# A change to a kernel

A Trainium2 kernel in raw Bass. Each change is traced through the code before it is run; then its result is given, and at the end why.

## The inputs

From the reference program:

~~~python
D_MODEL = 2048
BATCH = 1
SEQ = 512
DEPTH = 1
NSA_HEADS = 16
NSA_GROUPS = 4
NSA_HPG = NSA_HEADS // NSA_GROUPS
NSA_DIM = 64
NSA_WIDTH = NSA_HEADS * NSA_DIM
KV_WIDTH = NSA_GROUPS * NSA_DIM
N_KV_STREAMS = 6
CMP_BLOCK = 32
CMP_STRIDE = 16
CMP_HIDDEN = 256
SEL_BLOCK = 64
SEL_TOPK = 16
WINDOW = 512
QUERY_BLOCK = 128
SGU_GROUPS = 8
SGU_GROUP_DIM = 128
SGU_WIDTH = SGU_GROUPS * SGU_GROUP_DIM
SGU_CHUNK = 128
N_BRANCHES = 2
MEM_TOKENS = 256
MEM_HEADS = 4
MEM_DIM = 128
MEM_WIDTH = MEM_HEADS * MEM_DIM
FFN_HIDDEN = (8 * D_MODEL + 3 * 256 - 1) // (3 * 256) * 256
NORM_EPS = 1e-6
MASK_VALUE = -1e30
FORCED_SCORE = 1e6
IN_SPLITS = (NSA_WIDTH, N_KV_STREAMS * KV_WIDTH, NSA_HEADS * 3, SGU_WIDTH, SGU_WIDTH, N_BRANCHES * D_MODEL)
IN_WIDTH = sum(IN_SPLITS)
kernel_name = "hybrid_nsa_sgu_gated_block"
~~~

The reference program's inputs, by name, type and shape:

~~~text
x: float32 [1, 512, 2048]
mem: float32 [1, 256, 2048]
norm_mix_g: float32 [1, 2048]
w_in: float32 [1, 2048, 8752]
cmp_pe_k: float32 [1, 32, 64]
cmp_k_w1: float32 [1, 2048, 256]
cmp_k_b1: float32 [1, 256]
cmp_k_w2: float32 [1, 256, 64]
cmp_pe_v: float32 [1, 32, 64]
cmp_v_w1: float32 [1, 2048, 256]
cmp_v_b1: float32 [1, 256]
cmp_v_w2: float32 [1, 256, 64]
sgu_ln_g: float32 [1, 1024]
sgu_ln_b: float32 [1, 1024]
sgu_ws: float32 [1, 8, 128, 128]
sgu_b: float32 [1, 8, 128]
w_proj_a: float32 [1, 1024, 2048]
w_proj_b: float32 [1, 1024, 2048]
w_mix_out: float32 [1, 2048, 2048]
norm_cross_g: float32 [1, 2048]
norm_mem_g: float32 [1, 2048]
w_mq: float32 [1, 2048, 512]
w_mkv: float32 [1, 2048, 1024]
w_mo: float32 [1, 512, 2048]
norm_ffn_g: float32 [1, 2048]
w_ffn_in: float32 [1, 2048, 11264]
w_ffn_out: float32 [1, 5632, 2048]
norm_final_g: float32 [2048]
~~~

## The kernel

This version passes the check below. Parts that the changes do not touch are left out, as marked.

~~~python
import concourse.bass as bass
from concourse import mybir
from contextlib import ExitStack
F32 = mybir.dt.float32
F32R = mybir.dt.float32r
BF16 = mybir.dt.bfloat16
ACT = mybir.ActivationFunctionType
ALU = mybir.AluOpType
AX = mybir.AxisListType
P = 128
T = 512
TC = T // P
D = 2048
DK = D // P
MEM = 256
MC = MEM // P
HEADS, GROUPS, HD = 16, 4, 64
# ... lines 18 to 23 left out
FF = (8 * D + 3 * 256 - 1) // (3 * 256) * 256
FK = FF // P
PLAIN = 3
PAIRS = FK - PLAIN
HK, HT = DK // 2, T // 2
# ... lines 29 to 34 left out
KIB = 1024
# ... lines 36 to 53 left out
        self.first = prev is None
# ... lines 55 to 62 left out
    def at(self, p):
        return p // 2, p % 2
# ... lines 65 to 69 left out
NCP = 32
CMP, SEL, WIN = range(3)
# ... lines 72 to 109 left out
    at, left, spent = [], list(range(tiles)), 0
# ... lines 111 to 138 left out
def natural(p):
    return p % 2 == 1 or p == PAIRS - 1
def build(nc, x, mem, norm_mix_g, w_in, cmp_pe_k, cmp_k_w1, cmp_k_b1, cmp_k_w2, cmp_pe_v, cmp_v_w1,
# ... lines 142 to 146 left out
    with ExitStack() as ctx:
        def sem(name):
            return ctx.enter_context(nc.semaphore(name))
        base = (nc.sbuf_base + 63) // 64 * 64
        A = base + 32 * KIB
        B = A + 64 * KIB
        B2 = B + 32 * KIB
        C = B + 64 * KIB
        K = C + 40 * KIB
        def at(name, shape, dt, offset):
            return nc.alloc_sbuf_tensor_at(name, shape, dt, offset=offset)
# ... lines 158 to 193 left out
        oa_lo = at("oa_lo", [P, 8, T], F32R, B2 + 16 * KIB)
# ... lines 195 to 206 left out
        pb = at("pb", [P, 2, T], F32, C + 12 * KIB)
        gate_in = at("gate_in", [P, 2, 2, T], F32, C + 16 * KIB)
        merged = at("merged", [P, 2, T], F32, C + 24 * KIB)
        xt = at("xt", [P, DK, T], F32, B)
        x_cols = at("x_cols", [P, 2, TC, P], F32, C)
        sq = at("sq", [P, 2, T], F32, C + 4 * KIB)
        tok_hi = at("tok_hi", [P, DK, T], F32R, B2)
        tok_lo = at("tok_lo", [P, DK, T], F32R, C + 8 * KIB)
        mo_hi = at("mo_hi", [P, MH, T], F32R, A)
        mo_lo = at("mo_lo", [P, MH, T], F32R, A + 8 * KIB)
        mk_t = at("mk_t", [P, MH, MEM], F32, A + 16 * KIB)
        mv_rows = at("mv_rows", [P, MC, 512], F32, A + 20 * KIB)
        mq_t = at("mq_t", [P, MH, T], F32, A + 24 * KIB)
        m_prob = at("m_prob", [P, 3, MEM], F32, A + 32 * KIB)
# ... lines 221 to 227 left out
        raw_f = [at("raw_f0", [P, 2, 2, HK * P], F32, A), at("raw_f1", [P, 2, 2, HK * P], F32, base)]
        wf_hi = [at(f"wf_hi{i}", [P, HK, P], F32R, o) for i, o in enumerate((base + 16 * KIB, A + 16 * KIB, base + 20 * KIB))]
        wf_lo = [at(f"wf_lo{i}", [P, HK, P], F32R, o) for i, o in enumerate((base + 24 * KIB, A + 20 * KIB, base + 28 * KIB))]
        t_at = [(A + (24 + 8 * k) * KIB, A + (28 + 8 * k) * KIB) for k in range(5)] + \
               [(B + 4 * k * KIB, B + (16 + 4 * k) * KIB) for k in range(3)]
# ... lines 233 to 243 stand in the diff
        h_lo = at("h_lo", [P, 4, HT], F32R, C + 4 * KIB)
        h_sum = spare_lo[:, 0:4, HT:T]
        hs_lo, hs_hi = tok_lo[:, 0:4, HT:T], tok_lo[:, 4:8, HT:T]
        tail = (nc.sbuf_usable_end - 3 * KIB) // 64 * 64
        h_hi = at("h_hi", [P, 3, HT], F32R, tail)
        acc = at("acc", [P, TC, D], F32, B2)
# ... lines 250 to 256 left out
        h_first = [tok_hi[:, 0:8].rearrange("p (a b) t -> p a b t", b=4)[:, :, 2:4, 0:HT]] + \
                  [tok_lo[:, 4 * i:4 * i + 4, 0:HT].rearrange("p (m w) t -> p m w t", w=2) for i in range(2)] + \
                  [at(f"h_first{j}", [P, 2, 2, HT], F32R, A + (4 * j - 12) * KIB)[:] for j in range(3, 7)]
# ... lines 260 to 283 left out
        ffn_rms_bc = const("ffn_rms_bc", [P, T])
# ... lines 285 to 298 left out
        bank = [banks[:, b] for b in range(8)]
# ... lines 300 to 422 left out
        t_summed = sem("t_summed")
        t_hi_done = sem("t_hi_done")
        t_lo_done = sem("t_lo_done")
        f_landed = [sem("f_landed0"), sem("f_landed1")]
        sums_done = sem("sums_done")
        f_hi = sem("f_hi")
        f_lo = sem("f_lo")
        f_unit = sem("f_unit")
        p_kept = sem("p_kept")
        joined = sem("joined")
        z_silu = sem("z_silu")
        z_done = sem("z_done")
        blocks_kept, sums_kept = sem("blocks_kept"), sem("sums_kept")
        plain_back = sem("plain_back")
        h_landed = [sem(f"h_landed{i}") for i in range(4)]
        s1_copied = sem("s1_copied")
        s1_added = sem("s1_added")
# ... lines 440 to 444 left out
        block = ctx.enter_context(nc.Block())
        def wait(eng, s, value):
            if not isinstance(value, int) or value > 0:
                eng.wait_ge(s, value)
# ... lines 449 to 468 left out
            return (PH["mk"] if p < 4 else PH["mv"],) + PH["mk"].at(p % 4)
        UNITS = 7 * PAIRS
# ... lines 471 to 480 stand in the diff
        REST_AT = {7: 0, 8: 1, 9: 2, 10: 3}
        F0_ITEMS = 8 * PLAIN
        GRAN0 = [UNITS + sum(7 * OUT_H[c] // 2 for c, _ in OUT_RUNS[:cb]) for cb in range(len(OUT_RUNS) + 1)]
        GRANULES = [(cb, j, q) for cb, (c, _) in enumerate(OUT_RUNS) for j in range(7) for q in range(OUT_H[c] // 2)]
        def halves_of(cb):
            return OUT_H[OUT_RUNS[cb][0]] // 2
        def granule(cb, j, q=0):
            return GRAN0[cb] + j * halves_of(cb) + q
        def unit_end(cb, j):
            return granule(cb, j) + halves_of(cb)
# ... lines 491 to 506 stand in the diff
        W_LANDED = {}
        count = [*PH["end"].landed0, landed_pair(PAIRS - 1), landed_pair(PAIRS - 2)]
        for k, (cb, what) in enumerate(W_ORDER):
            before = count[k % 4]
            count[k % 4] += 16 * loads(cb)
            W_LANDED[cb, what] = k % 4, before, count[k % 4]
        def w_raw(cb, what):
            if cb == 0:
                return wo_first[what]
            return wo_raw[(4 * (cb - 1) + what) % 6][:, 0:2 * halves_of(cb)]
        def w_sum(tile, cb):
            return tile[:, 4 - 2 * halves_of(cb):4]
        W_FREE = {G0: 4, G1: 5, U0: 4, U1: 6}
# ... lines 520 to 546 left out
        fi_v = w_ffn_in[0].rearrange("(k p) n -> p k n", p=P)
# ... lines 548 to 551 left out
        def _(sp):
# ... lines 553 to 622 left out
            def blocks_out(n):
                sp.wait_ge(t_hi_done, HK + 2 * n + 1)
                sp.dma_start(h_dram[4:7, :, n, 0].rearrange("j p t -> p j t"), h_hi[:].bitcast(F32)).then_inc(blocks_kept, 16)
                sp.wait_ge(t_lo_done, HK + 2 * n + 1)
                sp.dma_start(h_dram[4:7, :, n, 1].rearrange("j p t -> p j t"), h_lo[:, 1:4].bitcast(F32)).then_inc(blocks_kept, 16)
            def sums_out(n):
                sp.wait_ge(t_hi_done, HK + 2 * n + 2)
                sp.dma_start(h_dram[0:4, :, n, 0].rearrange("j p t -> p j t"), hs_hi.bitcast(F32)).then_inc(sums_kept, 16)
                sp.wait_ge(t_lo_done, HK + 2 * n + 2)
                sp.dma_start(h_dram[0:4, :, n, 1].rearrange("j p t -> p j t"), hs_lo.bitcast(F32)).then_inc(sums_kept, 16)
            for p in range(PAIRS):
                if p == 1:
                    sp.wait_ge(split_done, PH["f0"].end())
                if p >= 2:
                    sp.wait_ge(f_lo, 7 * (p - 1))
# ... lines 638 to 643 stand in the diff
                    sums_out((p - 4) // 2)
            def weights_in(cb, what):
                c, b = OUT_RUNS[cb]
                f = 2 * OF * b + OF * W_COL[what]
                k, before, _ = W_LANDED[cb, what]
                if cb > 0:
                    q = 4 * (cb - 1) + what
                    if q >= 6:
                        old, kind = divmod(q - 6, 4)
                        sp.wait_ge(f_lo, unit_end(old + 1, W_FREE[kind]))
                    wait(sp, w_landed[k], before)
                for k0, k1, m in weight_rows(c):
                    n = hidden_tile(m, W_HALF[what])
                    sp.dma_start(w_raw(cb, what)[:, k0:k1], fo_v[:, n:n + 2 * (k1 - k0) - 1:2, f:f + OF]).then_inc(w_landed[k], 16)
            def s1_in(cb):
                c, b = OUT_RUNS[cb]
                f = 2 * OF * b + OF
                if cb > 0:
                    sp.wait_ge(f_lo, unit_end(cb - 1, 1))
                    sp.wait_ge(sums_done, w_sum_at(cb - 1, 2, halves_of(cb - 1) - 1))
                for k0, k1, m in weight_rows(c):
                    n = hidden_tile(m, 0)
                    sp.dma_start(w_sum(wo_s1, cb)[:, k0:k1], fo_v[:, n:n + 2 * (k1 - k0) - 1:2, f:f + OF]).then_inc(s1_copied, 16)
            def blocks_in(c, j):
                if c > 1 or c == 1 and j < 4:
                    sp.wait_ge(f_unit, unit_end(2 * c - 1, FREE_FIRST[j] if c == 1 else j))
                wait(sp, h_landed[j % 4], H_BEFORE[c, j])
                m0, dst = OUT_M0[c], h_full[j][:] if c else h_first[j]
                if (c, j) == (0, 0):
                    for m in range(OUT_H[0]):
                        sp.dma_start(dst[:, m].bitcast(F32), h_dram[BLOCK_OF[j], :, m]).then_inc(h_landed[0], 16)
                    return
                sp.dma_start(dst.bitcast(F32), h_dram[BLOCK_OF[j], :, m0:m0 + OUT_H[c]]).then_inc(h_landed[j % 4], 16)
            def plain_in(n, tile, swapped):
                for half in range(2):
                    at = 2 * (1 - swapped) + (1 - half if swapped else half)
                    sp.dma_start(h_rows[:, at], ff_dram[tile * P:(tile + 1) * P, half * HT:(half + 1) * HT]).then_inc(plain_back, 16)
            sp.wait_ge(f_lo, 7 * (PAIRS - 1))
            weights_in(0, G0)
            weights_in(0, U0)
            weights_in(0, U1)
            weights_in(0, G1)
            sp.wait_ge(f_unit, 7 * (PAIRS - 1) + 1)
            for j in range(3):
                blocks_in(0, j)
# ... lines 689 to 701 stand in the diff
            for cb, (c, b) in enumerate(OUT_RUNS):
                def next_blocks(j):
                    if b == 1 and c + 1 < len(OUT_H) and (c > 0 or j < 4):
                        blocks_in(c + 1, j)
                if cb == 1:
                    sp.wait_ge(blocks_kept, 32 * (PAIRS // 2))
                    plain_in(0, PLAIN - 1, True)
                if cb == 3:
                    blocks_out(PAIRS // 2)
# ... lines 711 to 714 left out
                if cb == 5:
                    blocks_out(PAIRS // 2 + 1)
                    sums_out(PAIRS // 2 + 1)
                if cb == 6:
                    sp.wait_ge(blocks_kept, 32 * (FK // 2))
                    sp.wait_ge(sums_kept, 32 * (FK // 2))
# ... lines 721 to 750 left out
        def _(pe):
# ... lines 752 to 763 left out
            def group(ph, i, u, hi, lo, n=T, m=P, extra=None, ready=None, low=None, free=None):
# ... lines 765 to 769 left out
                dst = bank[b][0:m, 0:n]
# ... lines 771 to 820 left out
            def first(i):
# ... lines 822 to 942 left out
            def token_rows(n):
                i, u = ph.at(n)
                b, k0 = divmod(n, 4)
                for q in range(4):
                    k = 4 * k0 + q
                    pe.wait_ge(split_done, ph.quarter(i, u) + q + 1)
                    for c in range(TC):
                        dst, rows = bank[4 * b + c][:], slice(c * P, (c + 1) * P)
# ... lines 951 to 976 left out
            def sgu_u(i):
                for u in range(2):
                    first = isinstance(i, int) and u == 0
# ... lines 980 to 986 left out
            def ab(i):
                for u in range(2):
                    for a, (h, l) in enumerate(((oa_hi, oa_lo), (ob_hi, ob_lo))):
                        wait(pe, banks_read, ph.group(i, u) + a - 1)
                        dst = bank[(ph.group0 + a) % 2][:]
# ... lines 992 to 1039 left out
            for step in range(M_STEPS):
# ... lines 1041 to 1059 left out
                first = qi == 0
# ... lines 1061 to 1086 left out
            for n in range(2 * PLAIN):
                i, u = ph.at(n)
                dst = bank[(ph.group0 + n) % 2][:]
                pe.wait_ge(banks_read, ph.group0 + n - 1)
                for q in range(4):
                    if n == 0:
                        pe.wait_ge(xg_lo, DK + 4 * q + 4)
                    quarter(ph, i, u, q, dst, *tok, q == 0, q == 3, 4 * q)
                    if n == 0 and q == 2:
                        pe.wait_ge(summed, 2 * DK)
                        for c in range(TC):
# ... lines 1098 to 1136 stand in the diff
                pe.wait_ge(*read_at(cb - 1, 5))
                wait(pe, rest_added, 2 * k + th)
                for t in range(2):
# ... lines 1140 to 1142 left out
            for g, (cb, j, q) in enumerate(GRANULES, UNITS):
                c, b = OUT_RUNS[cb]
                pe.wait_ge(f_lo, g + 1)
# ... lines 1146 to 1148 left out
                    pe.wait_ge(*(read_at(cb, 1) if j == 3 else read_at(cb - 1, 5 if j == 5 else 3)))
                if q == 0 and j in (2, 4, 6):
                    pe.wait_ge(*read_at(cb, j - 2))
# ... lines 1152 to 1158 stand in the diff
                    pe.wait_ge(rest_added, 2 * REST_AT[cb] + 2)
                h = (h_full if c else h_first)[j]
                for k in range(2):
                    for t in range(2):
                        dst = bank[bank_of(cb, j) + t]
                        hi, lo = (h[:, 2 * q + k, w, t * P:(t + 1) * P] for w in range(2))
                        last = k == 1 and q == halves_of(cb) - 1
                        pe.matmul(dst, hi, wo_hi[g % 3][:, k], start=STARTS[j] and q == 0 and k == 0, stop=False, skip_group_check=True)
                        pe.matmul(dst, lo, wo_hi[g % 3][:, k], start=False, stop=False, skip_group_check=True)
                        mm = pe.matmul(dst, hi, wo_lo[g % 3][:, k], start=False, stop=last, skip_group_check=True)
                mm.then_inc(f_unit, 1)
        @block.vector
        def _(dve):
            def split(ph, i, u, width=P, quarters=None):
                s = ph.slot(u)
                for q in quarters or range(ph.nq):
# ... lines 1175 to 1178 left out
                    src = raw[:, s, 4 * q:4 * q + 4, 0:width]
                    dve.tensor_copy(w_hi[:, q, :, 0:width], src).then_inc(hi_done, 1)
                    dve.wait_ge(hi_done, n + 1)
                    dve.tensor_tensor(w_lo[:, q, :, 0:width], src, w_hi[:, q, :, 0:width].bitcast(F32), ALU.subtract).then_inc(split_done, 1)
# ... lines 1183 to 1193 left out
            def low(ph, i, u, q):
# ... lines 1195 to 1197 left out
                dve.tensor_tensor(w_lo[:, q], raw[:, s, 4 * q:4 * q + 4], w_hi[:, q].bitcast(F32), ALU.subtract).then_inc(split_done, 1)
# ... lines 1199 to 1244 left out
            def key_low(n):
                i, u = divmod(n, 2)
                src = bank[(PH["k"].group0 + n) % 2]
# ... lines 1248 to 1281 left out
            def query_low(hu):
                j, pr, qi = HALVES[hu]
                for e in range(2):
                    rows = slice(e * HD, (e + 1) * HD)
# ... lines 1286 to 1434 left out
            def square_sum(n):
                dve.wait_ge(squared, DK + n + 1)
                dve.wait_ge(summed, DK + n)
                dve.tensor_tensor(sumsq[:], sumsq[:], mo_sq[:, n % 2], ALU.add).then_inc(summed, 1)
            ph = PH["mo"]
            dve.wait_ge(sumsq_zero, 2)
            for n in range(DK):
                dve.wait_ge(quarters_done, ph.quarter0 + n + 1)
                dve.tensor_tensor(xt[:, n], xt[:, n], bank[MO_BANKS[n] if n < 4 else (ph.group0 + n) % 2][:], ALU.add).then_inc(banks_read, 1)
# ... lines 1444 to 1455 left out
            def token_sums(k):
# ... lines 1457 to 1465 left out
                dve.tensor_scalar(t[:, 2], a[:, HT:T], gk, None, ALU.mult).then_inc(t_summed, 1)
                dve.wait_ge(t_summed, 5 * k + 1)
                dve.scalar_tensor_tensor(out=t[:, 0], in0=a[:, 0:HT], scalar=gk, in1=t[:, 2], op0=ALU.mult, op1=ALU.subtract).then_inc(t_summed, 1)
                dve.wait_ge(t_summed, 5 * k + 2)
                dve.scalar_tensor_tensor(out=t[:, 1], in0=b[:, HT:T], scalar=gh, in1=t[:, 0], op0=ALU.mult, op1=ALU.add).then_inc(t_summed, 1)
                dve.scalar_tensor_tensor(out=t[:, 2], in0=b[:, HT:T], scalar=gh, in1=t[:, 2], op0=ALU.mult, op1=ALU.subtract).then_inc(t_summed, 1)
                dve.wait_ge(t_summed, 5 * k + 4)
                dve.scalar_tensor_tensor(out=t[:, 3], in0=b[:, 0:HT], scalar=gh, in1=t[:, 1], op0=ALU.mult, op1=ALU.subtract).then_inc(t_summed, 1)
            def token_low(k):
                dve.wait_ge(t_hi_done, k + 1)
# ... lines 1476 to 1499 stand in the diff
                n, q = divmod(item, 4)
                low(PH["f0"], *PH["f0"].at(n), q)
                if item == 8:
                    inverse(1, ffn_rms_bc)
                    dve.wait_ge(norm_root, 3)
                    dve.reciprocal(rstd[:], ss[:]).then_inc(norm_inv, 1)
                if item % 8 == 0 or item == F0_ITEMS - 1:
# ... lines 1507 to 1509 left out
                    dve.tensor_tensor(gated[:], ffn_rms_bc[:], bank[PH["f0"].group(i, 0) % 2][:], ALU.mult).then_inc(banks_read, 1)
                if item - 1 in T_AT:
                    token_low(T_AT[item - 1])
# ... lines 1513 to 1522 stand in the diff
            def out_source(cb, j, q):
                if j == 1:
# ... lines 1525 to 1527 left out
                return w_raw(cb, {0: G0, 4: U0, 5: G1, 6: U1}[j])[:, 2 * q:2 * q + 2]
            def out_low(g):
                dve.wait_ge(f_hi, g + 1)
                dve.tensor_tensor(wo_lo[g % 3][:], out_source(*GRANULES[g - UNITS]), wo_hi[g % 3][:].bitcast(F32), ALU.subtract).then_inc(f_lo, 1)
            def landed(cb, what):
                k, _, value = W_LANDED[cb, what]
                dve.wait_ge(w_landed[k], value)
# ... lines 1535 to 1541 stand in the diff
                    dve.wait_ge(sums_done, w_sum_at(cb, 1, 0))
                else:
                    dve.wait_ge(s1_added, s1_at(cb))
                landed(cb, G0)
                dve.wait_ge(f_lo, unit_end(cb - 1, 3) if cb else UNITS)
                dve.tensor_tensor(out_source(cb, 2, q), out_source(cb, 1, q), out_source(cb, 0, q), ALU.subtract).then_inc(sums_done, 1)
            def out_sum4(cb, q):
                landed(cb, G1)
                dve.wait_ge(f_lo, granule(cb, 2, q) + 1)
                dve.tensor_tensor(out_source(cb, 3, q), out_source(cb, 2, q), out_source(cb, 5, q), ALU.subtract).then_inc(sums_done, 1)
            def out_sum3(cb, q):
                landed(cb, U0)
                dve.tensor_tensor(out_source(cb, 4, q), out_source(cb, 0, q), out_source(cb, 4, q), ALU.subtract).then_inc(sums_done, 1)
            def blocks_low(n):
                dve.wait_ge(t_hi_done, HK + 2 * n + 1)
                dve.wait_ge(t_summed, 5 * HK + 3 * n + 3)
                dve.tensor_tensor(h_lo[:, 1:4], h_rows[:, 1:4], h_hi[:].bitcast(F32), ALU.subtract).then_inc(t_lo_done, 1)
            def block_sums_low(n):
                dve.wait_ge(t_hi_done, HK + 2 * n + 2)
                dve.tensor_tensor(hs_lo, h_sum, hs_hi.bitcast(F32), ALU.subtract).then_inc(t_lo_done, 1)
            def evacuate(cb, j):
                b = bank_of(cb, j)
                dve.wait_ge(f_unit, unit_end(cb, j))
                if j in (3, 4, 5):
                    dve.wait_ge(*read_at(cb, {3: 2, 4: 1, 5: 0}[j]))
                if cb >= 2:
                    dve.wait_ge(*read_at(cb - 2, j))
# ... lines 1569 to 1627 stand in the diff
                dve.wait_ge(x_turned, DK + 2 * k + th + 1)
                dve.wait_ge(*read_at(cb, 3 if th else 1))
                for t in range(2):
                    a = dve.scalar_tensor_tensor(out=acc[:, 2 * th + t, f:f + OF], in0=bank[6 + t], scalar=ss[:, 2 * th + t:2 * th + t + 1],
                                                 in1=acc[:, 2 * th + t, f:f + OF], op0=ALU.mult, op1=ALU.add)
                a.then_inc(rest_added, 1)
            def finish_scale(th):
                dve.wait_ge(squared, 2 * DK + 4 + 4 * (2 - th))
                dve.tensor_reduce(ss[:, 2 * th:2 * th + 2], y_part[:, 2 * th:2 * th + 2], AX.X, ALU.add).then_inc(summed, 1)
# ... lines 1637 to 1640 left out
                dve.tensor_tensor(y_scale[:, 2 * th:2 * th + 2], y_scale[:, 2 * th:2 * th + 2], rstd[:, 2 * th:2 * th + 2], ALU.mult).then_inc(rstd_done, 1)
            def finish_rows(c, th):
                dve.wait_ge(rstd_done, 1 + 2 * (2 - th))
                dve.wait_ge(final_g_landed, 16)
                dve.scalar_tensor_tensor(out=acc[:, c], in0=acc[:, c], scalar=y_scale[:, c:c + 1], in1=final_g_bc[:],
                                         op0=ALU.mult, op1=ALU.mult).then_inc(y_done, 1)
# ... lines 1647 to 1693 left out
        def _(act):
# ... lines 1695 to 1787 left out
            def cmp_streams(i):
                for u in range(2):
                    src = result(ph, i, u)
# ... lines 1791 to 1807 left out
            for n in range(4):
                i, u = divmod(n, 2)
                src = result(ph, i, u)
# ... lines 1811 to 1825 left out
            for n in range(4):
                i, u = divmod(n, 2)
                src = result(ph, i, u)
# ... lines 1829 to 1846 left out
            def exps(step):
# ... lines 1848 to 1855 left out
                for e, b in kinds:
                    n = NCP if b == CMP else (qi + 1) * P
                    own = 3 * e + b
                    dst = prob_c[:, hu % 2, e * NCP:(e + 1) * NCP] if b == CMP else prob[:, hu % 2, 2 * (b - 1) + e, 0:n]
# ... lines 1860 to 1918 left out
            def sgu_u(i):
                for u in range(2):
# ... lines 1921 to 1926 left out
                    src = result(ph, i, u)
# ... lines 1928 to 1942 left out
            def ab(i):
                for u in range(2):
                    n = i * 2 + u
                    src = result(ph, i, u, 0, 2)
# ... lines 1947 to 1950 left out
                    src = result(ph, i, u, 1, 4)
# ... lines 1952 to 1957 left out
            def wo(i):
                for u in range(2):
# ... lines 1960 to 1963 left out
                    act.activation(tok_hi[:, ds(n, 1), :], xt[:, ds(n, 1), :], ACT.Copy, scale=cols[:, ds(n + G_CROSS, 1)]).then_inc(xg_hi, 1)
# ... lines 1965 to 1985 left out
            def gained(n):
                act.wait_ge(banks_read, ph.group0 + n + 1)
                act.activation(tok_hi[:, n], xt[:, n], ACT.Copy, scale=cols[:, n + G_FFN:n + G_FFN + 1]).then_inc(xg_hi, 1)
# ... lines 1989 to 1992 left out
            for n in range(DK):
                p, q = divmod(n + 4, 4)
# ... lines 1995 to 2000 left out
            gained(DK - 1)
            def token_high(k):
# ... lines 2003 to 2015 stand in the diff
                act.wait_ge(banks_read, PH["f0"].group(i, 0) + 1)
                act.activation(gated[:], gated[:], ACT.Silu).then_inc(gate_silu, 1)
            def plain_up(i):
                src = result(PH["f0"], i, 1)
                wait(act, ff_done, i)
                act.activation(up[:], src[:], ACT.Copy).then_inc(banks_read, 1)
# ... lines 2022 to 2024 left out
            for item in range(4, F0_ITEMS):
                n, q = divmod(item, 4)
                high(PH["f0"], *PH["f0"].at(n), q)
                if item == 7:
                    root(1, ffn_rms_bc)
# ... lines 2030 to 2045 left out
            def blocks_high(n):
                act.wait_ge(z_done, min(2 * n + 2, PAIRS))
                wait(act, blocks_kept, 32 * n)
                act.activation(h_hi[:], h_rows[:, 1:4], ACT.Copy).then_inc(t_hi_done, 1)
            def block_sums_high(n):
                act.wait_ge(t_summed, 5 * HK + 3 * n + 3)
                wait(act, sums_kept, 32 * n)
                act.activation(hs_hi, h_sum, ACT.Copy).then_inc(t_hi_done, 1)
            def out_high(g):
                cb, j, q = GRANULES[g - UNITS]
                if j == 1:
                    if cb < 2:
                        act.wait_ge(sums_done, w_sum_at(cb, 1, 0))
                    else:
                        act.wait_ge(s1_added, s1_at(cb))
                    src = w_sum(wo_s1, cb)
                elif j in (2, 3):
                    act.wait_ge(sums_done, w_sum_at(cb, j, q))
                    src = w_sum(wo_s2, cb)
                else:
                    what = {0: G0, 4: U0, 5: G1, 6: U1}[j]
                    if j == 4:
                        act.wait_ge(sums_done, w_sum_at(cb, j, q))
                    k, _, value = W_LANDED[cb, what]
                    act.wait_ge(w_landed[k], value)
                    src = w_raw(cb, what)
                act.wait_ge(f_unit, g - 2)
                act.activation(wo_hi[g % 3][:], src[:, 2 * q:2 * q + 2], ACT.Copy).then_inc(f_hi, 1)
            def keep(cb, j):
                b = bank_of(cb, j)
                act.wait_ge(f_unit, unit_end(cb, j))
# ... lines 2077 to 2085 left out
            for p in range(PAIRS):
                r = p % 2
                def ahead(j):
                    g = 7 * p + j + 2
                    if g == 2:
                        act.wait_ge(quarters_done, PH["f0"].end())
                    if g < UNITS:
# ... lines 2093 to 2122 stand in the diff
                if q == 0 and j > 0 and cb < 2 and j - 1 in BY_ACT:
                    keep(cb, j - 1)
                if q == 0 and j == 0 and cb in (1, 2):
                    keep(cb - 1, 6)
                if UNITS < g < GRAN0[-1] - 2:
# ... lines 2128 to 2155 left out
        def _(pool):
# ... lines 2157 to 2176 left out
            for s in range(2):
                for g in range(GROUPS):
                    src = kv_src[:, s, g].rearrange("p (n k a) -> p a k n", k=8, a=2)[:, 0]
# ... lines 2180 to 2226 left out
            def ab(i):
                for u in range(2):
# ... lines 2229 to 2236 left out
                    pool.tensor_tensor(act_lo[:, ds(n, 1), :], merged[:, u], act_hi[:, ds(n, 1), :].bitcast(F32), ALU.subtract).then_inc(merge_lo_done, 1)
# ... lines 2238 to 2241 left out
            def total(buf, sqr, n):
                pool.wait_ge(squared, n + 1)
                wait(pool, summed, n)
                pool.tensor_tensor(buf[:], buf[:], sqr, ALU.add).then_inc(summed, 1)
# ... lines 2246 to 2253 left out
            for i in range(PLAIN):
# ... lines 2255 to 2257 left out
                pool.tensor_tensor(ff[:], gated[:], up[:], ALU.mult).then_inc(ff_done, 1)
            def add_rows(cb):
                c, b = OUT_RUNS[cb]
                f = 2 * OF * b + OF
                pool.wait_ge(s1_copied, s1_at(cb))
                for k0, k1, m in weight_rows(c):
                    n = hidden_tile(m, 1)
                    pool.dma_start(w_sum(wo_s1, cb)[:, k0:k1], fo_v[:, n:n + 2 * (k1 - k0) - 1:2, f:f + OF], accum_op=ALU.add).then_inc(s1_added, 16)
            def block_sums(n):
                wait(pool, sums_kept, 32 * n)
                at = 5 * HK + 3 * n
                pool.tensor_tensor(h_sum[:, 0:2], h_rows[:, 1:4:2], h_rows[:, 0:1].broadcast_to([P, 2, HT]), ALU.subtract).then_inc(t_summed, 1)
                pool.wait_ge(t_summed, at + 1)
                pool.tensor_tensor(h_sum[:, 2], h_rows[:, 3], h_sum[:, 0], ALU.add).then_inc(t_summed, 1)
                pool.wait_ge(t_summed, at + 2)
                pool.tensor_tensor(h_sum[:, 3], h_rows[:, 2], h_sum[:, 2], ALU.subtract).then_inc(t_summed, 1)
            for p in range(PAIRS):
                n = p // 2
# ... lines 2276 to 2289 stand in the diff
                    pool.wait_ge(plain_back, 32 if cb == 3 else 96)
                    block_sums(PAIRS // 2 + cb // 2 - 1)
# ... lines 2292 to 2314 left out
~~~

## The check

Each version is built for the chip and then run in the instruction-level simulator with its race detector on. The run must end, and the outputs must be finite and agree with the reference within bounds. A version can fail by a data race, a semaphore race, a deadlock, NaN or inf, wrong values, a read of memory that it has not written, or a refusal by the build. The simulator fills memory that was never written with NaN and refuses most reads of bytes that still belong to an earlier tile.

## Change 1, to the kernel above

~~~diff
--- before.py
+++ after.py
@@ -233,11 +233,14 @@
         t_hi = [at(f"t_hi{k}", [P, 4, HT], F32R, t_at[k][0]) for k in range(HK)]
         t_lo = [at(f"t_lo{k}", [P, 4, HT], F32R, t_at[k][1]) for k in range(HK)]
         t_sum = [at(f"t_sum{k}", [P, 4, HT], F32, t_at[k][1]) for k in range(HK)]
+        t_hl = [at(f"t_hl{k}", [P, 2, (t_at[k][1] - t_at[k][0]) // 4], F32R, t_at[k][0]) for k in range(HK)]
+        tok_hl = at("tok_hl", [P, 2, 10 * KIB], F32R, B2 - 8 * KIB)
         s1 = at("s1", [P, HK * P], F32, B + 12 * KIB)
         s2 = at("s2", [P, HK * P], F32, B + 28 * KIB)
         spare_hi = at("spare_hi", [P, HK, T], F32, B2)
         spare_lo = at("spare_lo", [P, HK, T], F32, C + 8 * KIB)
-        p1, p5, u2, u3 = ([spare_hi[:, 2 * j + r, HT:T] for r in range(2)] for j in range(4))
+        corners = spare_hi[:, 0:4, HT:T].rearrange("p (c h) t -> p c h t", h=2)
+        p5 = spare_hi[:, 4:6, HT:T]
         z = at("z", [P, T], F32, C)
         z_up = at("z_up", [P, T], F32, C + 2 * KIB)
         h_rows = at("h_rows", [P, 4, HT], F32, C + 4 * KIB)
@@ -471,10 +474,10 @@
         def landed_pair(p):
             return 32 * (p // 2 + 1)
         def sum_at(j, p):
-            if j == 4:
-                return 4 * p + (5 if p + 1 < PAIRS else 4)
-            return j if p == 0 else 4 * p + (0, 2, 3)[j - 1]
-        U2, U3, C22, Z0, C21, C12, Z1 = range(1, 8)
+            if j < 3:
+                return j if p == 0 else 3 * p + 2
+            return 3 * p + (4 if j == 3 else 3)
+        C11, D22, C22, D12, JOIN, ZED, C21 = range(1, 8)
         def join_at(what, p):
             return 7 * p + what
         T_AT = {4 + 2 * k: k for k in range(HK)}
@@ -491,16 +494,16 @@
         SUM_ORDER = {1: 1, 2: 2, 4: 3, 3: 4}
         def w_sum_at(cb, j, q):
             if cb < 2:
-                return 4 * PAIRS + 4 * cb + SUM_ORDER[j]
-            return 4 * PAIRS + 8 + sum(3 * halves_of(k) for k in range(2, cb)) + (j - 2) * halves_of(cb) + q + 1
+                return 3 * PAIRS + 1 + 4 * cb + SUM_ORDER[j]
+            return 3 * PAIRS + 1 + 8 + sum(3 * halves_of(k) for k in range(2, cb)) + (j - 2) * halves_of(cb) + q + 1
         def loads(cb):
             return len(weight_rows(OUT_RUNS[cb][0]))
         def s1_at(cb):
-            return 16 * sum(loads(k) for k in range(2, cb + 1))
+            return 16 * (PAIRS - 1) + 16 * sum(loads(k) for k in range(2, cb + 1))
         G0, G1, U0, U1 = range(4)
         W_COL = (0, 0, 1, 1)
         W_HALF = (0, 1, 0, 1)
-        W_ORDER = [(0, G0), (0, U0), (0, U1), (0, G1), (1, U0), (1, U1), (1, G0), (1, G1), (2, G0), (2, G1)]
+        W_ORDER = [(0, G0), (0, U0), (0, U1), (0, G1), (2, G0), (2, G1), (1, U0), (1, U1), (1, G0), (1, G1)]
         for cb in range(1, len(OUT_RUNS) - 1):
             W_ORDER += [(cb + 1, G1)] * (cb > 1) + [(cb + 1, U0)] + [(cb + 2, G0)] * (cb + 2 < len(OUT_RUNS)) + [(cb + 1, U1)]
         w_landed = [raw_landed[0], raw_landed[1], f_landed[0], f_landed[1]]
@@ -638,6 +641,9 @@
                 for a in range(2):
                     col = a * FF + (PLAIN + p) * P
                     sp.dma_start(raw_f[p % 2][:, a].rearrange("p h (k n) -> p (h k) n", n=P), fi_v[:, :, col:col + P]).then_inc(f_landed[p % 2], 16)
+                if p > 0:
+                    sp.wait_ge(f_lo, 7 * (p - 1) + 2)
+                    sp.dma_start(s1[:].rearrange("p (k n) -> p k n", n=P), fi_v[:, 0:HK, FF + (PLAIN + p) * P:FF + (PLAIN + p + 1) * P]).then_inc(s1_copied, 16)
                 if p >= 3 and p % 2 == 1:
                     blocks_out((p - 3) // 2)
                 if p >= 4 and p % 2 == 0:
@@ -689,13 +695,13 @@
             sp.wait_ge(f_lo, UNITS)
             for j in range(3, 7):
                 blocks_in(0, j)
+            blocks_out(PAIRS // 2 - 1)
             sp.wait_ge(f_unit, UNITS - 1)
+            weights_in(2, G0)
+            weights_in(2, G1)
+            sp.wait_ge(f_unit, UNITS)
             for what in (U0, U1, G0, G1):
                 weights_in(1, what)
-            blocks_out(PAIRS // 2 - 1)
-            sp.wait_ge(f_unit, UNITS)
-            weights_in(2, G0)
-            weights_in(2, G1)
             sums_out(PAIRS // 2 - 1)
             for j in range(4, 7):
                 blocks_in(1, j)
@@ -1098,39 +1104,39 @@
                             pe.matmul(bank[5][:, c:c + 1], sumsq[:, c * P:(c + 1) * P], ones[:, 0:1], start=True, stop=True)
                         norm_total(sumsq, 2 * DK)
             pe.wait_ge(norm_root, 3)
-            def unit(p, j, dst, start, hi, lo):
-                g = 7 * p + j
+            def unit(p, pos, dst, start, both):
+                g = 7 * p + pos
                 pe.wait_ge(f_lo, g + 1)
                 w_h, w_l = wf_hi[g % 3], wf_lo[g % 3]
                 for k in range(HK):
                     last = k == HK - 1
-                    pe.matmul(dst, w_h[:, k], hi(k), start=start and k == 0, stop=False, skip_group_check=True)
-                    pe.matmul(dst, w_h[:, k], lo(k), start=False, stop=False, skip_group_check=True)
-                    mm = pe.matmul(dst, w_l[:, k], hi(k), start=False, stop=last, skip_group_check=True)
+                    pe.matmul(dst, w_h[:, k], both(k), start=start and k == 0, stop=False, skip_group_check=True)
+                    mm = pe.matmul(dst[:, 0], w_l[:, k], both(k)[:, 0], start=False, stop=last, skip_group_check=True)
                 mm.then_inc(f_unit, 1)
             def turned_sum(x):
-                return (lambda k: t_hi[k][:, x]), (lambda k: t_lo[k][:, x])
+                return lambda k: t_hl[k][:, :, x * HT:(x + 1) * HT]
             def token(half, rows):
-                return (lambda k: tok_hi[:, half * HK + k, rows * HT:(rows + 1) * HT]), (lambda k: tok_lo[:, half * HK + k, rows * HT:(rows + 1) * HT])
+                first = 2 * KIB + half * HK * T + rows * HT
+                return lambda k: tok_hl[:, :, first + k * T:first + k * T + HT]
             for p in range(PAIRS):
                 r = p % 2
-                bx, by, bz = (bank[2 * m + r][:, 0:HT] for m in (1, 2, 3))
-                wait(pe, joined, join_at(Z0, p - 2))
-                unit(p, 0, bz, True, *token(0, 0))
+                bx, by, bz = (bank[2 * m + r].rearrange("p (h t) -> p h t", h=2) for m in (1, 2, 3))
+                wait(pe, joined, join_at(C21, p - 2))
+                unit(p, 0, bx, True, token(0, 0))
                 if p == 0:
                     pe.wait_ge(t_lo_done, HK)
-                wait(pe, joined, join_at(C21, p - 2))
-                unit(p, 1, bx, True, *turned_sum(1))
-                wait(pe, joined, join_at(C12, p - 2))
-                unit(p, 2, by, True, *turned_sum(0))
-                pe.wait_ge(joined, join_at(U2, p))
-                unit(p, 3, bx, False, *turned_sum(2))
-                pe.wait_ge(p_kept, 2 * p + 1)
-                unit(p, 4, bz, False, *token(1, 0))
-                pe.wait_ge(joined, join_at(U3, p))
-                unit(p, 5, bx, False, *turned_sum(3))
-                pe.wait_ge(p_kept, 2 * p + 2)
-                unit(p, 6, by, False, *token(1, 1))
+                wait(pe, joined, join_at(D12, p - 2))
+                unit(p, 1, by, True, turned_sum(0))
+                pe.wait_ge(p_kept, 3 * p + 1)
+                unit(p, 2, bx, False, turned_sum(1))
+                wait(pe, joined, join_at(C11, p - 2))
+                unit(p, 3, bz, True, token(1, 0))
+                pe.wait_ge(p_kept, 3 * p + 3)
+                unit(p, 4, bx, False, turned_sum(2))
+                pe.wait_ge(p_kept, 3 * p + 2)
+                unit(p, 5, by, False, token(1, 1))
+                pe.wait_ge(joined, join_at(D22, p))
+                unit(p, 6, bx, False, turned_sum(3))
             def turn_rest(cb, th):
                 k = REST_AT[cb]
                 pe.wait_ge(rest_landed, 16 * (k + 1))
@@ -1152,7 +1158,9 @@
                 if q == 0 and j == 0 and cb > 1:
                     pe.wait_ge(*read_at(cb - 2, 6))
                 if (cb, j) == (0, 1):
-                    pe.wait_ge(joined, join_at(C12, PAIRS - 1))
+                    pe.wait_ge(joined, join_at(D12, PAIRS - 1))
+                if (cb, j) == (1, 0):
+                    pe.wait_ge(joined, join_at(C21, PAIRS - 1))
                 if cb in REST_AT and q == 0 and j in (2, 4):
                     turn_rest(cb, j // 2 - 1)
                 if cb in REST_AT and q == 0 and j == 5:
@@ -1476,24 +1484,26 @@
                 dve.tensor_tensor(t_lo[k][:], t_sum[k][:], t_hi[k][:].bitcast(F32), ALU.subtract).then_inc(t_lo_done, 1)
             def block(p, row, col):
                 return raw_f[p % 2][:, row, col]
-            def sum1(p):
-                wait(dve, f_lo, 7 * (p - 1) + 3)
+            def sum1():
+                dve.wait_ge(f_landed[0], landed_pair(0))
+                dve.tensor_tensor(s1[:], block(0, 1, 0), block(0, 1, 1), ALU.add).then_inc(sums_done, 1)
+            def sum2(p):
+                wait(dve, f_lo, 7 * p - 1)
                 dve.wait_ge(f_landed[p % 2], landed_pair(p))
-                dve.tensor_tensor(s1[:], block(p, 1, 0), block(p, 1, 1), ALU.add).then_inc(sums_done, 1)
-            def sum2(p):
-                wait(dve, f_lo, 7 * p)
-                dve.wait_ge(sums_done, sum_at(1, p))
+                if p == 0:
+                    dve.wait_ge(sums_done, sum_at(1, 0))
+                else:
+                    dve.wait_ge(s1_added, 16 * p)
                 dve.tensor_tensor(s2[:], s1[:], block(p, 0, 0), ALU.subtract).then_inc(sums_done, 1)
             def sum3(p):
-                dve.wait_ge(sums_done, sum_at(1, p))
                 dve.tensor_tensor(block(p, 1, 0), block(p, 0, 0), block(p, 1, 0), ALU.subtract).then_inc(sums_done, 1)
             def sum4(p):
-                dve.wait_ge(f_lo, 7 * p + 2)
+                dve.wait_ge(f_lo, 7 * p + 3)
                 dve.wait_ge(sums_done, sum_at(2, p))
                 dve.tensor_tensor(s2[:], s2[:], block(p, 0, 1), ALU.subtract).then_inc(sums_done, 1)
             def unit_low(g):
-                p, j = divmod(g, 7)
-                src = (block(p, 0, 0), s2[:], s1[:], block(p, 1, 0), block(p, 0, 1), block(p, 1, 1), s2[:])[j]
+                p, pos = divmod(g, 7)
+                src = (block(p, 0, 0), s1[:], s2[:], block(p, 0, 1), block(p, 1, 0), s2[:], block(p, 1, 1))[pos]
                 dve.wait_ge(f_hi, g + 1)
                 dve.tensor_tensor(wf_lo[g % 3][:].rearrange("p k n -> p (k n)"), src, wf_hi[g % 3][:].rearrange("p k n -> p (k n)").bitcast(F32), ALU.subtract).then_inc(f_lo, 1)
             for item in range(4, F0_ITEMS):
@@ -1513,10 +1523,9 @@
                 if item in T_AT:
                     token_sums(T_AT[item])
                 if item == F0_ITEMS - 3:
-                    sum1(0)
+                    sum1()
                 if item == F0_ITEMS - 2:
                     sum2(0)
-                    sum3(0)
                 if item == F0_ITEMS - 1:
                     unit_low(0)
             unit_low(1)
@@ -1535,7 +1544,7 @@
             def out_sum1(cb):
                 landed(cb, U0)
                 landed(cb, U1)
-                dve.wait_ge(f_lo, unit_end(0, 1) if cb else 7 * (PAIRS - 1) + 3)
+                dve.wait_ge(f_lo, unit_end(0, 1) if cb else 7 * (PAIRS - 1) + 2)
                 dve.tensor_tensor(out_source(cb, 1, 0), out_source(cb, 4, 0), out_source(cb, 6, 0), ALU.add).then_inc(sums_done, 1)
             def out_sum2(cb, q):
                 if cb < 2:
@@ -1569,59 +1578,74 @@
                 if cb in REST_AT and j >= 4:
                     dve.wait_ge(rest_added, 2 * REST_AT[cb] + 2)
                 dve.tensor_tensor(acc_at(cb, j), acc_at(cb, j), banks[:, b:b + 2], EVAC[j][2]).then_inc(banks_read, 1)
+            def block_sums(n):
+                dve.wait_ge(z_done, 2 * n + 2)
+                wait(dve, sums_kept, 32 * n)
+                at = 5 * HK + 3 * n
+                dve.tensor_tensor(h_sum[:, 0:2], h_rows[:, 1:4:2], h_rows[:, 0:1].broadcast_to([P, 2, HT]), ALU.subtract).then_inc(t_summed, 1)
+                dve.wait_ge(t_summed, at + 1)
+                dve.tensor_tensor(h_sum[:, 2], h_rows[:, 3], h_sum[:, 0], ALU.add).then_inc(t_summed, 1)
+                dve.wait_ge(t_summed, at + 2)
+                dve.tensor_tensor(h_sum[:, 3], h_rows[:, 2], h_sum[:, 2], ALU.subtract).then_inc(t_summed, 1)
+            def c21(p):
+                bx = bank[2 + p % 2]
+                dve.wait_ge(f_unit, 7 * p + 7)
+                dve.tensor_reduce(z_up[:, 0:HT] if natural(p) else z_up[:, HT:T], bx.rearrange("p (h t) -> p t h", h=2), AX.X, ALU.add).then_inc(joined, 1)
             for p in range(PAIRS):
                 r = p % 2
-                bx, by, bz = (bank[2 * m + r][:, 0:HT] for m in (1, 2, 3))
-                def ahead(j):
-                    g = 7 * p + j + 2
+                bx, by, bz = (bank[2 * m + r].rearrange("p (h t) -> p h t", h=2) for m in (1, 2, 3))
+                first, second = (0, 1) if natural(p) else (1, 0)
+                p1, u2 = corners[:, first], corners[:, second]
+                def ahead(pos):
+                    g = 7 * p + pos + 2
                     if g < UNITS:
                         unit_low(g)
                     else:
                         out_low(g)
+                if p > 0:
+                    c21(p - 1)
                 ahead(0)
+                sum4(p)
+                ahead(1)
+                sum3(p)
+                ahead(2)
                 if p >= 3 and p % 2 == 1:
                     block_sums_low((p - 3) // 2)
-                ahead(1)
-                dve.wait_ge(p_kept, 2 * p + 1)
-                dve.wait_ge(f_unit, 7 * p + 2)
-                dve.tensor_tensor(u2[r], p1[r], bx, ALU.add).then_inc(joined, 1)
-                if p + 1 < PAIRS:
-                    sum1(p + 1)
-                ahead(2)
-                sum4(p)
                 ahead(3)
+                if p >= 2 and p % 2 == 0:
+                    block_sums(p // 2 - 1)
+                dve.wait_ge(p_kept, 3 * p + 1)
                 dve.wait_ge(f_unit, 7 * p + 4)
-                dve.tensor_tensor(u3[r], p1[r], bx, ALU.add).then_inc(joined, 1)
-                dve.wait_ge(joined, join_at(U3, p))
-                dve.wait_ge(p_kept, 2 * p + 2)
+                dve.tensor_tensor(p1, p1, bz, ALU.add).then_inc(joined, 1)
+                ahead(4)
+                if p >= 2 and p % 2 == 0:
+                    blocks_low(p // 2 - 1)
+                dve.wait_ge(p_kept, 3 * p + 2)
+                dve.wait_ge(f_unit, 7 * p + 5)
+                dve.tensor_tensor(p5, bx, p5, ALU.subtract).then_inc(joined, 1)
+                dve.wait_ge(joined, join_at(D22, p))
                 if p == 0:
                     dve.wait_ge(ff_done, PLAIN)
                 wait(dve, z_done, p)
-                first, second = (slice(0, HT), slice(HT, T)) if natural(p) else (slice(HT, T), slice(0, HT))
-                dve.tensor_tensor(z_up[:, second], u3[r], p5[r], ALU.subtract).then_inc(joined, 1)
-                ahead(4)
-                if p >= 2 and p % 2 == 0:
-                    blocks_low(p // 2 - 1)
-                dve.wait_ge(f_unit, 7 * p + 5)
-                dve.tensor_tensor(z[:, first], ffn_rms_bc[:, 0:HT], bz, ALU.mult).then_inc(joined, 1)
+                dve.tensor_tensor(z_up[:, second * HT:second * HT + HT], p5[:, 0], p5[:, 1], ALU.add).then_inc(joined, 1)
+                ahead(5)
                 if p + 1 < PAIRS:
                     sum2(p + 1)
                 else:
                     out_sum1(0)
-                ahead(5)
+                dve.wait_ge(p_kept, 3 * p + 3)
                 dve.wait_ge(f_unit, 7 * p + 6)
-                dve.tensor_tensor(z_up[:, first], p1[r], bx, ALU.add).then_inc(joined, 1)
-                if p + 1 < PAIRS:
-                    sum3(p + 1)
+                dve.tensor_tensor(u2, u2, by, ALU.subtract).then_inc(joined, 1)
+                dve.wait_ge(joined, join_at(D12, p))
+                dve.tensor_tensor(z[:].rearrange("p (c t) -> p c t", c=2), corners[:, :, 0], corners[:, :, 1], ALU.add).then_inc(joined, 1)
                 if p == PAIRS - 1:
                     out_sum2(0, 0)
                 ahead(6)
                 if p == PAIRS - 1:
                     out_sum3(0, 0)
-                dve.wait_ge(f_unit, 7 * p + 7)
-                dve.tensor_tensor(u2[r], u2[r], by, ALU.subtract).then_inc(joined, 1)
-                dve.wait_ge(joined, join_at(C12, p))
-                dve.tensor_tensor(z[:, second], u2[r], ffn_rms_bc[:, HT:T], ALU.mult).then_inc(joined, 1)
+                dve.wait_ge(joined, join_at(JOIN, p))
+                dve.tensor_tensor(z[:], z[:], ffn_rms_bc[:], ALU.mult).then_inc(joined, 1)
+            c21(PAIRS - 1)
             def add_rest(cb, th):
                 k = REST_AT[cb]
                 f = 2 * OF * OUT_RUNS[cb][1] + OF * (k // 2)
@@ -2003,13 +2027,15 @@
                 act.wait_ge(t_summed, 5 * k + 5)
                 act.activation(t_hi[k][:], t_sum[k][:], ACT.Copy).then_inc(t_hi_done, 1)
             def unit_high(g):
-                p, j = divmod(g, 7)
+                p, pos = divmod(g, 7)
                 raws = raw_f[p % 2]
-                src = (raws[:, 0, 0], s2[:], s1[:], raws[:, 1, 0], raws[:, 0, 1], raws[:, 1, 1], s2[:])[j]
-                if j in (0, 4, 5):
+                src = (raws[:, 0, 0], s1[:], s2[:], raws[:, 0, 1], raws[:, 1, 0], s2[:], raws[:, 1, 1])[pos]
+                if pos in (0, 3, 6):
                     act.wait_ge(f_landed[p % 2], landed_pair(p))
+                elif pos == 1 and p > 0:
+                    act.wait_ge(s1_added, 16 * p)
                 else:
-                    act.wait_ge(sums_done, sum_at({1: 2, 2: 1, 3: 3, 6: 4}[j], p))
+                    act.wait_ge(sums_done, sum_at({1: 1, 2: 2, 4: 3, 5: 4}[pos], p))
                 wait(act, f_unit, g - 2)
                 act.activation(wf_hi[g % 3][:].rearrange("p k n -> p (k n)"), src, ACT.Copy).then_inc(f_hi, 1)
             def plain_gate(i):
@@ -2093,30 +2119,34 @@
                         unit_high(g)
                     else:
                         out_high(g)
+                bx, by = (bank[2 * m + r].rearrange("p (h t) -> p h t", h=2) for m in (1, 2))
+                first, second = (0, 1) if natural(p) else (1, 0)
                 ahead(0)
-                act.wait_ge(f_unit, 7 * p + 1)
-                wait(act, joined, join_at(C21, p - 2))
-                act.activation(p1[r], bank[6 + r][:, 0:HT], ACT.Copy).then_inc(p_kept, 1)
-                ahead(1)
                 if p == 0:
                     plain_store(PLAIN - 1)
                 if p > 0:
-                    act.wait_ge(joined, join_at(Z1, p - 1))
+                    act.wait_ge(joined, join_at(ZED, p - 1))
                     act.activation(z[:], z[:], ACT.Silu).then_inc(z_silu, 1)
+                act.wait_ge(f_unit, 7 * p + 1)
+                wait(act, joined, join_at(JOIN, p - 1))
+                act.activation(corners[:, first], bx, ACT.Copy).then_inc(p_kept, 1)
+                ahead(1)
+                wait(act, joined, join_at(C22, p - 1))
+                act.wait_ge(f_unit, 7 * p + 2)
+                act.activation(p5, by, ACT.Copy).then_inc(p_kept, 1)
                 ahead(2)
                 act.wait_ge(f_unit, 7 * p + 3)
-                wait(act, joined, join_at(C22, p - 2))
-                act.activation(p5[r], bank[4 + r][:, 0:HT], ACT.Copy).then_inc(p_kept, 1)
+                act.activation(corners[:, second], bx, ACT.Copy).then_inc(p_kept, 1)
                 ahead(3)
                 if p >= 2 and p % 2 == 0:
                     blocks_high(p // 2 - 1)
                 ahead(4)
-                ahead(5)
                 if p >= 2 and p % 2 == 0:
                     block_sums_high(p // 2 - 1)
+                ahead(5)
                 ahead(6)
             out_high(UNITS + 2)
-            act.wait_ge(joined, join_at(Z1, PAIRS - 1))
+            act.wait_ge(joined, join_at(ZED, PAIRS - 1))
             act.activation(z[:], z[:], ACT.Silu).then_inc(z_silu, 1)
             LAST = len(OUT_RUNS) - 1
             for g, (cb, j, q) in enumerate(GRANULES, UNITS):
@@ -2276,14 +2306,17 @@
                 if p == 0:
                     pool.wait_ge(plain_kept, 16 * PLAIN)
                 wait(pool, blocks_kept, 32 * n)
+                if n > 0:
+                    pool.wait_ge(t_summed, 5 * HK + 3 * n)
+                if p + 1 < PAIRS:
+                    col = FF + (PLAIN + p + 1) * P
+                    pool.wait_ge(s1_copied, 16 * (p + 1))
+                    pool.dma_start(s1[:].rearrange("p (k n) -> p k n", n=P), fi_v[:, HK:DK, col:col + P], accum_op=ALU.add).then_inc(s1_added, 16)
                 pool.wait_ge(z_silu, p + 1)
                 pool.wait_ge(joined, join_at(C21, p))
                 pool.wait_ge(joined, join_at(C22, p))
                 at = 2 if natural(p) else 0
                 pool.tensor_tensor(h_rows[:, at:at + 2].rearrange("p a t -> p (a t)"), z[:], z_up[:], ALU.mult).then_inc(z_done, 1)
-                if p % 2 == 1:
-                    pool.wait_ge(z_done, p + 1)
-                    block_sums(n)
             pool.wait_ge(z_done, PAIRS)
             for cb in range(2, len(OUT_RUNS)):
                 if cb in (3, 5):
~~~

### Trace

1. Diff in order.
- Tiles: `t_hl`, `tok_hl` alias the hi and lo tiles; `corners` and a single `p5` replace four pairs of tiles in `spare_hi`.
- Index maps: `sum_at` three per pair, `join_at` names reordered, `w_sum_at`, `s1_at`, `W_ORDER`.
- SP: for p > 0 `s1` now comes by DMA; end-of-loop loads reordered.
- PE: units reordered, 512-column moving operands, hi and lo products in separate bank halves.
- DVE: `sum1..4`, `unit_low`, new joins, `block_sums` moved from Pool, `c21`.
- ACT: `unit_high`, whole-bank copies. Pool: accumulating DMA into `s1`.

2. Aliases. `tok_hl` starts at B2-8 KiB = B+24 KiB with plane stride 40 KiB. Element 2 KiB of plane 0 is byte 8 KiB, so B2, which is `tok_hi`; plane 1 there is B+72 KiB = C+8 KiB, `tok_lo`. Largest index in `token(1, 1)`: 2048+4096+256+7*512+256 = 10240, the exact length. `t_hl` strides are 4 KiB (k<5) and 12 KiB (k=5..7), and `x*HT` stays below 1024. The operands name the right bytes.

3. PE arithmetic. `pe.matmul(dst, w_h[:, k], both(k)...)` puts hi*hi in half 0 and hi*lo in half 1; `dst[:, 0]` gets lo*hi. Each is 512 or 256 columns, one bank. The Trainium skill's PSUM page says that first_mm clears the bank's bits once and that later writes add where bits are set, so the first full-bank write followed by adds is sound. Does half 1 lacking a stop matter? That page says last_mm behaves as 0x0, and `skip_group_check=True` is passed.

4. Algebra. bx: P1 at pos 0, P1+P6 at pos 2, +P7 at pos 4, +P4 at pos 6. by: P5, then P5+P3. bz: P2. `p1 + bz` gives C11, `bx - p5` gives C22, `u2 - by` gives C12, the last bx gives C21. These equal the old sums, once halves are added by `JOIN`, `C22` and `tensor_reduce`.

5. Bank order. pos 0 waits `C21` of p-2; pos 1 waits `D12` of p-2; pos 2 waits p_kept 3p+1; pos 3 waits `C11` of p-2; pos 4 waits 3p+3; pos 5 waits 3p+2; pos 6 waits `D22`. ACT increments p_kept in the order P1, P5, U2, which matches. Joined increments per p on DVE: C11, D22, C22, D12, JOIN, ZED, and `c21(p)` at the head of p+1, so seven in the listed order. The banks are guarded within the pairs. The out-stage bank numbers (`bank_of`) are left out.

6. Sums. p=0: sum1 gives 1, sum2 gives 2, sum4 gives 3, sum3 gives 4; `sum_at(4,0)=3`, `sum_at(3,0)=4`. sum2(1) gives 5 = 3*1+2. FF=5632, FK=44, PAIRS=41; the total is 1+3*41=124 = `3*PAIRS + 1`. `out_sum1(0)` then makes 125 as `w_sum_at(0,1,0)` says.

7. `s1`. SP overwrites after f_lo 7(p-1)+2, when pos 1 of p-1 was split; `sum2(p-1)` precedes that split on DVE's strict FIFO. Pool waits s1_copied 16(p+1), then adds; readers wait s1_added 16p. Could Pool wait for ever? At p=2n it needs blocks_kept 32n, from `blocks_out(n-1)` at SP p=2n+1. There SP has already issued its s1 copy and needs `blocks_high` (ACT after ahead(3)) and `blocks_low` (DVE after ahead(4)), both before `sum2(2n+1)`. No cycle. For n=20, `blocks_out(19)` comes after f_lo 287, reached at DVE's ahead(4) of p=40, before `out_sum1(0)`; Pool no longer has an add to issue there.

8. `block_sums(n)` on DVE at p=2n+2 waits z_done 2n+2. That needs `c21(2n+1)`, done at the head of the same iteration, and ACT's silu after its ahead(0). Pool rewrites h_rows only after t_summed 5*HK+3n and blocks_kept. At p=40 DVE has done n=0..19, 60 increments; Pool's later `block_sums(20)` starts at 5*HK+60. Counts agree.

9. Reuse of `corners`, `p5`, `z`, `z_up`. ACT's P1 copy waits JOIN of p-1, its P5 copy waits C22 of p-1. DVE waits `z_done, p` before C22(p), hence before JOIN writes z. `c21(p-1)` writes z_up after the previous iteration's wait z_done p-1. Closed.

10. End loads. (2,G0),(2,G1) are issued after UNITS-1 and cb=1 after UNITS, and `W_ORDER` was changed to the same order, so the four landing semaphores count correctly. The tiles' addresses are left out.

11. The scaling of z. Old lines: `z[:, first]` = `ffn_rms_bc[:, 0:HT]` * bz and `z[:, second]` = `u2[r] * ffn_rms_bc[:, HT:T]`, with `first` = `slice(HT, T)` when p is not natural. So for an even p below 40, columns HT:T of z hold C11, whose tokens are 0:HT (`token(0, 0)`, `token(1, 0)`), and needed the factors of tokens 0:HT. New: `first, second = (0, 1) if natural(p) else (1, 0)`; `corners[:, first]` holds C11, and JOIN writes z by corner index. For p=0, z columns HT:T are again C11 and columns 0:HT are C12.

12. Then `dve.tensor_tensor(z[:], z[:], ffn_rms_bc[:], ALU.mult)` multiplies column by column. For p=0, C11's token 0 sits in column 256 and takes token 256's factor; token 256 takes token 0's. Does anything swap back? `ffn_rms_bc` is not altered by the diff, and `plain_gate` scaling uses it in token order for the plain tiles. Pool only multiplies z by z_up in the same swapped order. For p=1 and p=40, natural, the columns agree. So 20 of 41 pairs (p=0,2,..,38) get gates scaled with the other half's inverse rms before Silu.

13. Size. The factors of tokens t and t+256 are per-token norms and differ in general; at a width of 2048 a difference of a percent or more is expected even for even-handed data. That passes through Silu into nearly half of the hidden units. The kernel splits its FFN operands into hi and lo parts, so its bound is probably much tighter, though the bound itself is not printed.

14. Forecast. Synchronisation, counts and aliases close on the printed lines. The certain fault, on every schedule, is the swapped row factor in `ZED` for non-natural pairs: finite but wrong outputs. The remaining doubt is a loose bound, or an unseen bank or weight-tile address.

Verdict before the run: it gives wrong values (chance of passing: 10 in 100).

### Result

The version read memory that it had not written, or went out of bounds.

~~~text
RuntimeError: Attempt to read data for sbuf tensor tok_hl_161 (id: 118) accessed memory that's potentially conflicting with
  - tok_hi_106 (line 157, 
~~~

## Trying a fix

A read through `tok_hl` (id 118) reached bytes that belong to `tok_hi`; the message is cut after "line 157". `token(0, 0)` in unit 0 starts at element 2048 of plane 0, which is `B2`. ACT filled those bytes through `tok_hi`, and nothing writes through `tok_hl`. Step 2 checked addresses, not owners. The added `tok_hl` declaration, read by `unit`, sets it off. `t_hl` repeats the slip: its bytes are written as `t_hi[k]` and `t_lo[k]`. Writers and readers must share one allocation, so the single tiles become views of the pair tiles; this keeps the wide operand. Separately, step 11's swapped factor is real: for an even p below 40, `z[:, HT:T]` holds C11 but takes `ffn_rms_bc[:, HT:T]`. Each half needs its own tokens' factors.

~~~diff
--- before.py
+++ after.py
@@ -211,6 +211,6 @@
         x_cols = at("x_cols", [P, 2, TC, P], F32, C)
         sq = at("sq", [P, 2, T], F32, C + 4 * KIB)
-        tok_hi = at("tok_hi", [P, DK, T], F32R, B2)
-        tok_lo = at("tok_lo", [P, DK, T], F32R, C + 8 * KIB)
+        tok_hl = at("tok_hl", [P, 2, 4 + DK, T], F32R, B2 - 8 * KIB)
+        tok_hi, tok_lo = tok_hl[:, 0, 4:4 + DK], tok_hl[:, 1, 4:4 + DK]
         mo_hi = at("mo_hi", [P, MH, T], F32R, A)
         mo_lo = at("mo_lo", [P, MH, T], F32R, A + 8 * KIB)
@@ -231,9 +231,8 @@
         t_at = [(A + (24 + 8 * k) * KIB, A + (28 + 8 * k) * KIB) for k in range(5)] + \
                [(B + 4 * k * KIB, B + (16 + 4 * k) * KIB) for k in range(3)]
-        t_hi = [at(f"t_hi{k}", [P, 4, HT], F32R, t_at[k][0]) for k in range(HK)]
-        t_lo = [at(f"t_lo{k}", [P, 4, HT], F32R, t_at[k][1]) for k in range(HK)]
+        t_hl = [at(f"t_hl{k}", [P, 2, (t_at[k][1] - t_at[k][0]) // (4 * HT), HT], F32R, t_at[k][0]) for k in range(HK)]
+        t_hi = [t_hl[k][:, 0, 0:4] for k in range(HK)]
+        t_lo = [t_hl[k][:, 1, 0:4] for k in range(HK)]
         t_sum = [at(f"t_sum{k}", [P, 4, HT], F32, t_at[k][1]) for k in range(HK)]
-        t_hl = [at(f"t_hl{k}", [P, 2, (t_at[k][1] - t_at[k][0]) // 4], F32R, t_at[k][0]) for k in range(HK)]
-        tok_hl = at("tok_hl", [P, 2, 10 * KIB], F32R, B2 - 8 * KIB)
         s1 = at("s1", [P, HK * P], F32, B + 12 * KIB)
         s2 = at("s2", [P, HK * P], F32, B + 28 * KIB)
@@ -1115,8 +1114,7 @@
                 mm.then_inc(f_unit, 1)
             def turned_sum(x):
-                return lambda k: t_hl[k][:, :, x * HT:(x + 1) * HT]
+                return lambda k: t_hl[k][:, :, x]
             def token(half, rows):
-                first = 2 * KIB + half * HK * T + rows * HT
-                return lambda k: tok_hl[:, :, first + k * T:first + k * T + HT]
+                return lambda k: tok_hl[:, :, 4 + half * HK + k, rows * HT:(rows + 1) * HT]
             for p in range(PAIRS):
                 r = p % 2
@@ -1645,5 +1643,7 @@
                     out_sum3(0, 0)
                 dve.wait_ge(joined, join_at(JOIN, p))
-                dve.tensor_tensor(z[:], z[:], ffn_rms_bc[:], ALU.mult).then_inc(joined, 1)
+                for rows, side in enumerate((first, second)):
+                    zed = dve.tensor_tensor(z[:, side * HT:(side + 1) * HT], z[:, side * HT:(side + 1) * HT], ffn_rms_bc[:, rows * HT:(rows + 1) * HT], ALU.mult)
+                zed.then_inc(joined, 1)
             c21(PAIRS - 1)
             def add_rest(cb, th):
~~~

Writes and paired reads now use one allocation at unchanged addresses: row 4 of 20 is `B2` and `C + 8 * KIB`, and the `t_hl` plane strides stay at 4 and 12 KiB. ZED still adds one to `joined`, on its second instruction, like `add_rest`. The risks are left-out uses of `tok_hi` or `tok_lo` that need a tensor rather than a view, dynamic slices of a view, and an end-stage fault that the early stop hid. A pass is more likely than not. Chance of passing: 66 in 100.

The patched version failed with a semaphore race.

~~~text
SemaphoreRace: SP (I-1057) increments semaphore 229:f_landed0 from 672 to 688 and is not ordered after Activation (I-25369)'s wait for it >= 672, which can be met by SP (I-1046) (incremented it to 656), SP (I-1047) (incremented it to 672) and also by SP (I-1047) (incremented it to 672) and this update: on hardware the wait may pass after either.
~~~

### A second try, on top of the first

The run shows the first fault gone: the ownership refusal no longer appears, and an ordering fault that it hid now shows. For `p = 40`, `landed_pair(40)` is 672; SP's I-1046 and I-1047 raise `f_landed0` to 656 and 672, and ACT waits for 672 in `unit_high`. I-1057 adds 16 more, the first load of `weights_in(0, U1)` on `w_landed[2]`. SP waits only for `f_lo` 280. Before the change, `sum1(40)` saw 672 before DVE issued unit 279, so 280 implied the landing. The change moved that wait into `sum2(40)`, after unit 280, so 280 no longer does. SP must know of 672 first. A direct wait supplies it; waiting for `f_lo` 281 would do so only through ACT's own wait.

~~~diff
--- before.py
+++ after.py
@@ -685,4 +685,5 @@
                     sp.dma_start(h_rows[:, at], ff_dram[tile * P:(tile + 1) * P, half * HT:(half + 1) * HT]).then_inc(plain_back, 16)
             sp.wait_ge(f_lo, 7 * (PAIRS - 1))
+            sp.wait_ge(f_landed[0], landed_pair(PAIRS - 1))
             weights_in(0, G0)
             weights_in(0, U0)
~~~

The increment to 688 now follows both increments that ACT's wait counted, which makes it safe. SP issued those loads itself, so the wait cannot deadlock, and no count changes. The other semaphore, `f_landed1`, is covered, because `f_lo` 280 follows waits for 640. For `cb > 0`, `weights_in` already waits for `before`. What remains is another race or a wrong value in the reordered end loads, whose addresses are left out. Chance of passing: 77 in 100.

The patched version passed the check.

The pass confirms both cures: the pair tiles share an owner with their writers, and SP's wait puts the increment to 688 after the two that ACT counted. The wait gives up only the chance to issue the first end loads before 672. No run tested the `t_hl` views alone, so they are not shown to be needed. The first try's 12 KiB is a wrong figure: for tiles 5 to 7, `t_at` sets the two planes `B + 4 * k * KIB` and `B + (16 + 4 * k) * KIB` with `k` in `range(3)`, which are 16 KiB apart; the code computes that stride itself, so the views still keep the addresses. The patched version was not run on a chip.

## Why change 1 failed

The first rule comes from the check's text: most reads are refused when their bytes still belong to another tile, even where the addresses coincide. In the kernel before the change, PE read `tok_hi` and `tok_lo` under the names that wrote them. For this fault only the checker objects: the bytes are right, and PE's earlier plain matmuls wait on `xg_lo` before the token tiles are read.

The second rule concerns a wait for at least a count. An increment that the wait did not count is safe when it is ordered after the wait, or after the increments that the wait counted. Before the change, `sum1(p + 1)` on DVE supplied that order through the `f_lo` count on which SP waits.

The trace in hindsight. Step 2 went wrong. It gave the `t_hl` stride for k=5..7 as 12 KiB, where `t_at` makes it 16 KiB; that slip changes nothing, because the shape is computed from `t_at`. Its conclusion "The operands name the right bytes" holds, but it assumed that equal bytes suffice. Asking who writes under the new name would have shown that `gained` still writes `tok_hi` while `token` reads `tok_hl`. Step 14's "aliases close" repeats the error.

Step 10 checked that the four landing semaphores count correctly, which they do, but not that each new increment is ordered against the waits for the old counts. Step 14's claim that synchronisation closes therefore failed too. The question to ask was what `f_lo` 280 still implies once `sum1` no longer waits for the next pair's landing.

Steps 11 and 12 hold on the printed lines: in 20 of 41 pairs the halves of `z` meet the other half's factors. The patched version mends this, but neither failing run got as far as comparing outputs. So step 14's forecast of finite but wrong outputs missed the two faults that came first.

To carry over. When a change reads several existing tiles through a new tensor allocated over them, check that the writes also go through that tensor; matching addresses do not satisfy this simulator. When a change moves or removes a wait, check which later increments relied on it for their order, even where every count still agrees. An error such as the swapped factor, which leaves the values finite, can decide the result only if the run gets as far as the comparison.
